# A change to a kernel

A Trainium2 kernel in raw Bass. Each change is traced through the code before it is run; then its result is given, and at the end why.

## The inputs

From the reference program:

~~~python
D_MODEL = 1024
BATCH = 1
SEQ = 512
DEPTH = 1
NSA_HEADS = 8
NSA_KV_HEADS = 2
NSA_GROUP = NSA_HEADS // NSA_KV_HEADS
HEAD_DIM = 64
CMP_BLOCK = 32
CMP_STRIDE = 16
CMP_HIDDEN = 256
SEL_BLOCK = 64
SEL_TOPK = 8
WINDOW = 256
WIN_QBLOCK = 128
FORCE_SCORE = 1.0e4
RET_HEADS = 4
RET_QK_DIM = 64
RET_V_DIM = 128
RET_CHUNK = 128
D_FF = 4 * D_MODEL
ROPE_THETA = 10000.0
EPS = 1e-6
NEG_INF = -1.0e30
NSA_Q_DIM = NSA_HEADS * HEAD_DIM
NSA_KV_DIM = NSA_KV_HEADS * HEAD_DIM
NSA_GATE_DIM = 3 * NSA_HEADS
RET_QK_WIDTH = RET_HEADS * RET_QK_DIM
RET_V_WIDTH = RET_HEADS * RET_V_DIM
MIX_WIDTH = NSA_Q_DIM + RET_V_WIDTH
IN_SIZES = [NSA_Q_DIM, NSA_KV_DIM, NSA_KV_DIM, NSA_KV_DIM, NSA_KV_DIM, NSA_KV_DIM, NSA_KV_DIM,
            NSA_GATE_DIM, RET_QK_WIDTH, RET_QK_WIDTH, RET_V_WIDTH, RET_V_WIDTH]
IN_WIDTH = sum(IN_SIZES)
MLSTM_HEADS = 4
MLSTM_WIDTH = D_MODEL
MLSTM_VDIM = MLSTM_WIDTH // MLSTM_HEADS
MLSTM_QKDIM = MLSTM_VDIM // 2
MLSTM_CONV = 4
MLSTM_CHUNK = 64
def setup_inputs(seed=0):
    out = dict(first_inputs(seed))
    for name, value in second_inputs(seed + 1).items():
        if name != "x":
            out[name + "_2"] = value
    return out
def setup_inputs(seed=0):
    import zlib
    import numpy as np
    out = dict(_drawn_inputs(seed))
    spreads = {}
    factors = {'q_norm_w': 8.0,
     'k_norm_w': 8.0,
     'cmp_pe_k': 30.894,
     'cmp_pe_v': 7.093,
     'ret_norm_w': 3.652}
    for name, (base, spread) in spreads.items():
        noise = np.random.default_rng([zlib.crc32(name.encode()), seed]).standard_normal(out[name].shape)
        drawn = base * np.exp(spread * noise) if base else spread * noise
        out[name] = __import__('jax').numpy.asarray(drawn.astype(out[name].dtype))
    for name, factor in factors.items():
        out[name] = (out[name] * factor).astype(out[name].dtype)
    return out
~~~

## The kernel

This version passes the check below. Parts that the changes do not touch are left out, as marked.

~~~python
import math
from contextlib import ExitStack
import numpy as np
import concourse.bass as bass
from concourse import mybir
F32 = mybir.dt.float32
F32R = mybir.dt.float32r
ALU = mybir.AluOpType
ACT = mybir.ActivationFunctionType
AX = mybir.AxisListType.X
P = 128
S = 512
NT = S // P
D = 1024
DC = D // P
# ... lines 16 to 33 left out
VALUES = {"va": (3, 280, [[0, 1, 2, 3, 4], [5, 6, 7]]), "rv": (4, 512, [[0, 1, 2, 3], [4, 5, 6, 7]])}
# ... lines 35 to 45 left out
    for at, name in ((12, "rv"), (2, "va")):
# ... lines 47 to 87 left out
CON = {}
# ... lines 89 to 104 left out
    put("eps", np.tile([[RMS_EPS, LN_EPS]], (P, 1)))
# ... lines 106 to 120 left out
def build(nc, d, out):
    ctx = ExitStack()
    with ctx:
        sems = {}
        def sem(name):
            if name not in sems:
                sems[name] = ctx.enter_context(nc.semaphore(name))
            return sems[name]
# ... lines 129 to 134 left out
        def at(name, shape, off, dt=F32):
            return nc.alloc_sbuf_tensor_at(name, shape, dt, offset=off)
# ... lines 137 to 149 left out
        offX = region(16384)
        X = at("X", [P, NT, D], offX)
# ... lines 152 to 157 stand in the diff
        st4 = new("st4", [P, NT, 2, 6])
        nmr = new("nmr", [P, NT])
        mv = new("mv", [P, NT, 2])
        sd = new("sd", [P, NT])
        sdx = new("sdx", [P, NT])
        var = new("var", [P, NT])
        tot = new("tot", [P, NT])
        dev = new("dev", [P, NT])
        dd = new("dd", [P, 8])
        AEC = new("AEC", [P, 2, NT, 4])
# ... lines 168 to 176 left out
        ident = c_("ident")
        eps = {"rms": con[:, CON["eps"][0]:CON["eps"][0] + 1], "ln": con[:, CON["eps"][0] + 1:CON["eps"][0] + 2]}
# ... lines 179 to 210 left out
        SUM, MX, NM = (at(n, [P, 64], offS + 256 * i) for i, n in enumerate(("SUM", "MX", "NM")))
# ... lines 212 to 279 left out
        GB = rest("GB", [P, 2, D])
# ... lines 281 to 312 left out
        def full(name):
            pool, b, k = product[name]
            return sem(f"full_{pool}{b}"), k
# ... lines 316 to 324 left out
            def did(self, name):
                self.given[name] = self.given.get(name, 0) + 1
                return self.given[name]
            def due(self, name, k=1):
                self.waited[name] = self.waited.get(name, 0) + k
                return self.waited[name]
        @block.tensor
        def _(pe):
# ... lines 333 to 359 left out
            def gemm_pair(names):
                two = [bank("G") for _ in names]
                for k in range(DC):
                    pe.wait_ge(sem("A_ready"), T.due("A_ready"))
                    for name, (ps, where) in zip(names, two):
                        ins = blocks_of(ps, name, Ahi, Alo, [k])
                        if k == DC - 1:
                            done(ins, name, where)
            def turn(name, srcs, pool="T", width=P, rows=P, cols=P):
                ps, where = bank(pool)
                for i, s in enumerate(srcs):
                    ins = pe.transpose(ps[0:cols, i * width:i * width + rows], s, ident[0:rows, 0:rows])
                done(ins, name, where)
            def normed_rows(s):
                eight = {}
                for i in range(NT):
                    pe.wait_ge(sem("norm_rows"), T.due("norm_rows"))
                    for k in range(DC) if i else (0, 1, 4, 5, 6, 7, 2, 3):
# ... lines 378 to 384 stand in the diff
                g = INDEX[f"{name}.0.0"]
                part = [0]
                def products(ps, q, ks, half, i, k, stop):
                    b = FIRST_BLOCK[g + 2 * half + q] + 4 * (k - ks[0])
# ... lines 389 to 394 left out
                def split_ready(q, ks, half, k):
                    pe.wait_ge(sem("lo_split"), FIRST_BLOCK[g + 2 * half + q] // 4 + k - ks[0] + 1)
# ... lines 397 to 442 left out
            pe.wait_ge(sem("ident_in"), T.due("ident_in", 16))
# ... lines 444 to 450 left out
            def value_runs(name):
                per, cols, split = VALUES[name]
# ... lines 453 to 703 left out
            def run_outputs(half):
# ... lines 705 to 707 left out
                def cols(k):
# ... lines 709 to 824 left out
        def _(act):
            A = Count()
            split = [0]
            def hi_upto(t):
                while split[0] <= min(t, NTILES - 1):
# ... lines 830 to 837 left out
                    act.activation(whi[n % 2][:], raw[n % RAW][:], ACT.Copy).then_inc(sem("hi_split"), 1)
# ... lines 839 to 844 left out
                act.wait_ge(*full(name))
                return bank_of(name)
# ... lines 847 to 862 stand in the diff
                    act.wait_ge(*full(n))
                    ps = bank_of(n)
                    if s < 2:
                        act.activation(Ahi[:, k], ps[:], ACT.Copy, scale=p_(["ln1", "ln2"][s], k))\
                           .then_inc(sem("xT_high"), 1)
                    else:
                        m = (s - 2) * 24 + k
                        act.activation(FN[s][k][:], ps[:], ACT.Identity, scale=mod[:, m + 8:m + 9],
                                       bias=mod[:, m:m + 1]).then_inc(taken(n)[0], 1)
# ... lines 872 to 878 stand in the diff
                    act.wait_ge(sem("mod_ready"), A.due("mod_ready"))
                scaled(s)
            def through(name):
                for half in range(2):
# ... lines 883 to 896 stand in the diff
            def root_of_squares(n):
                if n in NORMED:
# ... lines 899 to 902 left out
                    act.activation(RS[:], ps[:], ACT.Abs_reciprocal_sqrt, bias=eps["rms"]).then_inc(taken(f"ssq_{n}")[0], 1)
            def halves_turned(n):
# ... lines 905 to 910 left out
                for b in range(4):
                    to, fr = 32 * b, 32 * (b ^ 1)
                    ins = act.activation(Fb[r % 2][to:to + 32], F4[r % 4][fr:fr + 32], ACT.Copy)
                ins.then_inc(sem("rot_ready"), 1)
            def branch_values(i):
                act.wait_ge(*full(f"vat{i}"))
                ps = bank_of(f"vat{i}")
                act.activation(VT[:, :, i], ps[:, 0:2 * P].rearrange("p (b c) -> p b c", b=2), ACT.Copy)
                act.activation(GT[:, i], ps[:, 2 * P:2 * P + 24], ACT.Copy).then_inc(taken(f"vat{i}")[0], 1)
            def head_values(i):
                act.wait_ge(*full(f"rvt{i}"))
                act.activation(RV[:, i], bank_of(f"rvt{i}")[:].rearrange("p (h c) -> p h c", h=RET_H), ACT.Copy)\
                   .then_inc(taken(f"rvt{i}")[0], 1)
            def head_spread(h):
                act.wait_ge(sem("rvar_ready"), A.due("rvar_ready"))
                act.activation(sd[:], sd[:], ACT.Sqrt).then_inc(sem("sd_ready"), 1)
            def c_exp(i):
# ... lines 928 to 930 left out
                act.activation(cP[i % 2][:], cS[i % 2][:], ACT.Exp, scale=DH ** -0.5).then_inc(sem("ce_ready"), 1)
# ... lines 932 to 936 left out
            def exps(u):
# ... lines 938 to 941 left out
                act.activation(Pr[u % RING][:, 0:n], sS[u % RING][:, 0:n], ACT.Exp, scale=-1.0,
                                      bias=NM[:, u:u + 1], accum_out=SUM[:, u:u + 1]).then_inc(sem("e_done"), 1)
                act.wait_ge(sem("e_done"), A.did("e_done"))
            for c, n in enumerate(WIN):
# ... lines 946 to 977 left out
                if n in NORMED:
# ... lines 979 to 981 left out
                    act.activation(f[:], ps[:], ACT.Copy).then_inc(taken(n)[0], 1)
                elif n in ROPED:
                    act.activation(f[:], ps[:], ACT.Copy).then_inc(taken(n)[0], 1)
                elif n == "vc":
                    act.activation(VC[:], ps[:], ACT.Copy).then_inc(taken(n)[0], 1)
# ... lines 987 to 1040 left out
            act.activation(sd[:], sd[:], ACT.Sqrt).then_inc(sem("sd_ready"), 1)
# ... lines 1042 to 1123 left out
            def head_decay(h):
                act.wait_ge(sem("nb_ready"), A.due("nb_ready"))
                nb = bank_of(f"nb{h}")
                for j in range(NT):
                    n = S - j * P
                    if n > P:
                        ins = act.activation(E[h % 2][:, TRI[j] + P:TRI[j] + n], nb[:, (j + 1) * P:S], ACT.Exp,
                                             bias=AEC[:, 0, j, h:h + 1])
                    if j == NT - 2:
                        ins.then_inc(taken(f"nb{h}")[0], 1)
                    act.activation(E[h % 2][:, TRI[j]:TRI[j] + P], NBd[:, j, :], ACT.Exp,
                                          bias=AEC[:, 0, j, h:h + 1]).then_inc(sem("e_ready"), 1)
# ... lines 1136 to 1144 left out
                act.activation(sd[:], sd[:], ACT.Sqrt).then_inc(sem("sd_ready"), 1)
                act.wait_ge(sem("sd_ready"), A.did("sd_ready"))
            def head_rows(h):
# ... lines 1148 to 1150 left out
                for i in range(NT):
                    n = f"mn{h}.{i}"
                    act.activation(H[:, i, :], bank_of(n)[:, 0:ML_DV], ACT.Identity, scale=sd[:, i:i + 1],
                                   bias=nmr[:, i:i + 1]).then_inc(taken(n)[0], 1)
# ... lines 1155 to 1173 left out
            for k, name in enumerate(SPILLED + [""]):
# ... lines 1175 to 1179 left out
                if name:
# ... lines 1181 to 1184 left out
                    act.activation(stage[k % 3][:], ps[:], ACT.Sigmoid if kind == "om" else ACT.Identity,
                                   bias=p_(f"b_{kind}", n)).then_inc(taken(name)[0], 1)
# ... lines 1187 to 1189 left out
                if k == 1:
                    act.wait_ge(sem("if_d"), A.due("if_d"))
                    act.activation(gr[0][32:36], gr[0][32:36], ACT.Exp, scale=-1.0).then_inc(sem("act_step"), 1)
                    act.wait_ge(sem("act_step"), A.did("act_step"))
                    act.activation(gr[0][32:36], gr[0][32:36], ACT.Ln, bias=1.0).then_inc(sem("if_a"), 1)
                    act.wait_ge(sem("if_a"), A.did("if_a"))
                if k == 4:
                    act.wait_ge(sem("if_d"), A.due("if_d"))
                    act.activation(gr[0][0:4], IF[32:36], ACT.Copy).then_inc(sem("if_a"), 1)
# ... lines 1199 to 1205 left out
                if k == 10:
                    act.wait_ge(*full("aec"))
                    ps = bank_of("aec")
                    act.activation(AEC[:].rearrange("p a b c -> p (a b c)"), ps[:, 0:32], ACT.Copy).then_inc(taken("aec")[0], 1)
# ... lines 1210 to 1238 left out
            for n in range(DC):
                for x, nm, fn, bias in [(1, "gv", ACT.Copy, None), (2, "gg", ACT.Sigmoid, None),
                                        (0, "md", ACT.Copy, None)]:
# ... lines 1242 to 1247 left out
                    kw = {"bias": p_(bias, n)} if bias else {}
# ... lines 1249 to 1254 left out
            def spread_of(i):
                act.wait_ge(sem("mean_ready"), A.due("mean_ready"))
# ... lines 1257 to 1264 stand in the diff
                root(i + 1, 2)
                normed_row(i, 3)
# ... lines 1267 to 1269 left out
            normed_row(NT - 1, 3)
            scaled(3)
            for g, kg in enumerate(FF2_GROUPS):
                for j in range(kg):
# ... lines 1274 to 1276 left out
                    act.activation(FV[:], ps[:], ACT.Copy).then_inc(taken(f"fv{g}.{j}")[0], 1)
                    ps = take(f"fg{g}.{j}")
                    act.activation(GP[:, 2:2 + S], ps[:], ACT.Copy).then_inc(taken(f"fg{g}.{j}")[0], 1)
# ... lines 1280 to 1286 left out
        def _(pool):
            def low_parts(a, b):
                with pool.Fori(0, (b - a) // 2) as pair:
                    for slot in range(2):
                        pool.wait_ge(sem("hi_split"), pair * 2 + (a + slot + 1))
                        for q in range(4):
                            part = slice(512 * q, 512 * q + 512)
                            pool.tensor_tensor(wlo[slot][:, part], raw[slot][:, part], rd(whi[slot][:, part]),
                                               ALU.subtract).then_inc(sem("lo_split"), 1)
            def low_part(t):
                pool.wait_ge(sem("hi_split"), t + 1)
                for q in range(4):
                    part = slice(512 * q, 512 * q + 512)
                    pool.tensor_tensor(wlo[t % 2][:, part], raw[t % RAW][:, part], rd(whi[t % 2][:, part]),
# ... lines 1301 to 1320 left out
            pool.wait_ge(sem("A_ready"), 3 * DC)
# ... lines 1322 to 1324 left out
                low_part(t + 1)
            t = last_tile(INDEX["mix.1.1"]) + 1
# ... lines 1327 to 1333 stand in the diff
                low_part(t + 1)
            low_parts(a, NTILES - NTILES % 2)
# ... lines 1336 to 1338 left out
        def _(dve):
            v = Count()
            tt, ts, stt = dve.tensor_tensor, dve.tensor_scalar, dve.scalar_tensor_tensor
            def half_stats(i, x):
                dve.bn_stats(st4[:, i, x, :], X[:, i, x * S:(x + 1) * S]).then_inc(sem("dve_step"), 1)
                dve.wait_ge(sem("dve_step"), v.did("dve_step"))
            def row_stats(i, rms):
                ins = dve.bn_aggr(mv[:, i, :], st4[:, i].rearrange("p a b -> p (a b)"))
                if rms:
                    ins.then_inc(sem("dve_step"), 1)
                    dve.wait_ge(sem("dve_step"), v.did("dve_step"))
# ... lines 1350 to 1364 stand in the diff
                    if s < 2:
                        dve.wait_ge(sem("xT_high"), v.due("xT_high"))
                        stt(Alo[:, k], bank_of(n)[:], p_(["ln1", "ln2"][s], k), rd(Ahi[:, k]), ALU.mult, ALU.subtract)\
                            .then_inc(taken(n)[0], 1)
                        dve.wait_ge(*taken(n))
                        dve.sem_inc(sem("A_ready"), 1)
# ... lines 1371 to 1374 left out
            def add_token(name, half, i, gain=None, alpha=None):
                n = f"{name}.{half}t{i}"
                dve.wait_ge(*full(n))
                ps = bank_of(n)
                x = X[:, i, half * S:(half + 1) * S]
                if gain is None:
                    if alpha is None:
                        ins = tt(x, x, ps[:], ALU.add)
                    else:
                        ins = stt(x, x, alpha, ps[:], ALU.mult, ALU.add)
                    ins.then_inc(taken(n)[0], 1)
                    dve.wait_ge(*taken(n))
                else:
                    t = G8[2]
                    tt(t[:], ps[:], gain[:, half * S:(half + 1) * S], ALU.mult).then_inc(taken(n)[0], 1)
# ... lines 1390 to 1392 left out
                    else:
                        ins = stt(x, x, alpha, t[:], ALU.mult, ALU.add)
                    ins.then_inc(sem("dve_step"), 1)
                    dve.wait_ge(sem("dve_step"), v.did("dve_step"))
# ... lines 1397 to 1406 left out
                dve.tensor_copy(hi, f).then_inc(sem("dve_step"), 1)
                dve.wait_ge(sem("dve_step"), v.did("dve_step"))
                tt(lo, f, rd(hi), ALU.subtract).then_inc(sem(name), 1)
                dve.wait_ge(sem(name), v.did(name))
            dve.memset(dd[:, 3:4], RMS_EPS)
            dve.memset(dev[:, 0:1], 1.0).then_inc(sem("seed_ready"), 1)
            for i in range(NT):
                dve.wait_ge(sem(f"x_in{i}"), 16)
# ... lines 1415 to 1423 stand in the diff
                dve.wait_ge(*taken(f"ssq_{n}"))
                w = p_("qn") if n[0] == "q" else p_("kn", ["kc", "ks", "kw"].index(n))
                f = F4[ROPED.index(n) % 4]
                stt(f[:], f[:], w, RS[:], ALU.mult, ALU.mult).then_inc(sem("rope_in"), 1)
                dve.wait_ge(sem("rope_in"), v.did("rope_in"))
                dve.sem_inc(sem("rs_used"), 1)
# ... lines 1430 to 1437 left out
                tt(o, f[:], rope[:, 0], ALU.mult).then_inc(sem("dve_step"), 1)
                dve.wait_ge(sem("rot_ready"), r + 1)
                tt(turned_[:], turned_[:], rope[:, 1], ALU.mult).then_inc(sem("dve_step"), 1)
                v.did("dve_step")
                dve.wait_ge(sem("dve_step"), v.did("dve_step"))
                tt(o, o, turned_[:], ALU.add).then_inc(sem("roped"), 1)
                dve.wait_ge(sem("roped"), v.did("roped"))
            def blocks_of(w):
                src, pe_ = ((kc2, "pek"), (vc2, "pev"))[w]
                view = src[:].rearrange("p g (n l) -> p l g n", l=16)
                for half in range(2):
# ... lines 1449 to 1473 left out
                dve.tensor_reduce(m8[0][:], c[:], AX, ALU.max).then_inc(sem("dve_step"), 1)
                dve.wait_ge(sem("dve_step"), v.did("dve_step"))
                tt(c[:], c[:], m8[0][:].unsqueeze(2).to_broadcast([P, HEADS, NCMP_PAD]), ALU.subtract).then_inc(sem("cs_ready"), 1)
                dve.wait_ge(sem("cs_ready"), v.did("cs_ready"))
            def cmp_probs(i):
# ... lines 1479 to 1481 left out
                dve.tensor_reduce(m8[1][:], c[:], AX, ALU.add).then_inc(sem("dve_step"), 1)
                dve.wait_ge(sem("dve_step"), v.did("dve_step"))
                dve.reciprocal(m8[2][:], m8[1][:]).then_inc(sem("dve_step"), 1)
                dve.wait_ge(sem("dve_step"), v.did("dve_step"))
                tt(m8[3][:], m8[2][:], GT[:, i, 0:8], ALU.mult)
                tt(c[:], c[:], m1, ALU.mult).then_inc(sem("dve_step"), 1)
                dve.wait_ge(sem("dve_step"), v.did("dve_step"))
                tt(c[:], c[:], m8[3][:].unsqueeze(2).to_broadcast([P, HEADS, NCMP_PAD]), ALU.mult).then_inc(sem("cp_ready"), 1)
                dve.wait_ge(sem("cp_ready"), v.did("cp_ready"))
            def decayed(k):
                for j in range(NT):
                    for h in (2 * k, 2 * k + 1):
# ... lines 1494 to 1500 left out
                        dve.sem_inc(sem("rw_ready"), 1)
# ... lines 1502 to 1514 left out
                dve.bn_stats(st4[:, NT - 1, 0, :], ps[:, (NT - 1) * P:]).then_inc(sem("dve_step"), 1)
                dve.wait_ge(sem("dve_step"), v.did("dve_step"))
                for i in range(NT - 1):
                    dve.bn_aggr(mv[:, i, :], st4[:, i, 0, :])
                dve.bn_aggr(mv[:, NT - 1, :], st4[:, NT - 1, 0, :]).then_inc(sem("dve_step"), 1)
                dve.wait_ge(sem("dve_step"), v.did("dve_step"))
                ts(sd[:], mv[:, :, 1], RMS_EPS, None, ALU.add).then_inc(sem("rvar_ready"), 1)
                dve.wait_ge(sem("rvar_ready"), v.did("rvar_ready"))
                dve.wait_ge(sem("sd_ready"), v.due("sd_ready"))
                dve.reciprocal(sd[:], sd[:]).then_inc(sem("dve_step"), 1)
                dve.wait_ge(sem("dve_step"), v.did("dve_step"))
# ... lines 1526 to 1549 left out
            for c in range(3, 13):
# ... lines 1551 to 1553 left out
                else:
                    dve.wait_ge(*taken(n))
                    dve.sem_inc(sem("rope_in"), 1)
# ... lines 1557 to 1591 left out
            def inverse(u):
                dve.wait_ge(sem("e_done"), u + 2)
                dve.reciprocal(MX[:, u:u + 2], SUM[:, u:u + 2]).then_inc(sem("inverse_ready"), 1)
# ... lines 1595 to 1602 left out
            def mixed(i):
# ... lines 1604 to 1606 left out
                cols = slice(i * P, (i + 1) * P)
                dve.tensor_copy(Bhi[:, 0:4, cols], o4).then_inc(sem("dve_step"), 1)
                dve.wait_ge(sem("dve_step"), v.did("dve_step"))
                tt(Blo[:, 0:4, cols], o4, rd(Bhi[:, 0:4, cols]), ALU.subtract).then_inc(taken(f"o{i}")[0], 1)
# ... lines 1611 to 1620 left out
            for c in range(4):
                dve.sem_inc(sem("B_ready"), 1)
# ... lines 1623 to 1631 left out
            dve.sem_inc(sem("mix_done"), 1)
            def rows_of(name, s):
                for i in range(NT):
                    add_token(name, 0, i)
                    half_stats(i, 0)
                for i in range(NT):
# ... lines 1638 to 1644 stand in the diff
            ada = [0]
            def ada_tile():
                t = ada[0]
# ... lines 1648 to 1659 left out
            def s5_angles():
                dve.wait_ge(sem("s5_a"), v.due("s5_a"))
                tt(c16(1), lre, c16(0), ALU.mult).then_inc(sem("dve_step"), 1)
                dve.wait_ge(sem("dve_step"), v.did("dve_step"))
                tt(c16(2), lim, c16(0), ALU.mult).then_inc(sem("s5_d"), 1)
                dve.wait_ge(sem("s5_d"), v.did("s5_d"))
                ts(c16(8), c16(2), 1.0 / (2 * math.pi), ROUND, ALU.mult, ALU.add).then_inc(sem("dve_step"), 1)
                dve.wait_ge(sem("dve_step"), v.did("dve_step"))
                ts(c16(8), c16(8), ROUND, None, ALU.subtract).then_inc(sem("dve_step"), 1)
                dve.wait_ge(sem("dve_step"), v.did("dve_step"))
# ... lines 1670 to 1672 left out
                for k in (c1, c2, c3):
                    stt(c16(2), c16(8), -k, c16(2), ALU.mult, ALU.add).then_inc(sem("dve_step"), 1)
                    dve.wait_ge(sem("dve_step"), v.did("dve_step"))
                ts(c16(5), c16(2), math.pi - 1e-6, -math.pi + 1e-6, ALU.min, ALU.max).then_inc(sem("dve_step"), 1)
                dve.wait_ge(sem("dve_step"), v.did("dve_step"))
                stt(c16(6), c16(5), -1.0, c16(5), ALU.mult, ALU.max).then_inc(sem("dve_step"), 1)
                dve.wait_ge(sem("dve_step"), v.did("dve_step"))
                ts(c16(6), c16(6), -1.0, math.pi / 2, ALU.mult, ALU.add).then_inc(sem("s5_d"), 1)
                dve.wait_ge(sem("s5_d"), v.did("s5_d"))
            def s5_factors():
                dve.wait_ge(sem("s5_a"), v.due("s5_a", 3))
                tt(ar1, mag, co, ALU.mult).then_inc(sem("dve_step"), 1)
                dve.wait_ge(sem("dve_step"), v.did("dve_step"))
                ts(ar1, ar1, 1.0, None, ALU.subtract).then_inc(sem("dve_step"), 1)
                dve.wait_ge(sem("dve_step"), v.did("dve_step"))
                tt(ai, mag, si, ALU.mult).then_inc(sem("dve_step"), 1)
                dve.wait_ge(sem("dve_step"), v.did("dve_step"))
                tt(den, lre, lre, ALU.mult).then_inc(sem("dve_step"), 1)
                dve.wait_ge(sem("dve_step"), v.did("dve_step"))
                tt(t1, lim, lim, ALU.mult).then_inc(sem("dve_step"), 1)
                dve.wait_ge(sem("dve_step"), v.did("dve_step"))
                tt(den, den, t1, ALU.add).then_inc(sem("dve_step"), 1)
                dve.wait_ge(sem("dve_step"), v.did("dve_step"))
                dve.reciprocal(den, den).then_inc(sem("dve_step"), 1)
                dve.wait_ge(sem("dve_step"), v.did("dve_step"))
                for z, (a, b_, op) in ((zr, (ar1, ai, ALU.add)), (zi, (ai, ar1, ALU.subtract))):
                    tt(t1, a, lre, ALU.mult).then_inc(sem("dve_step"), 1)
                    dve.wait_ge(sem("dve_step"), v.did("dve_step"))
                    tt(t2, b_, lim, ALU.mult).then_inc(sem("dve_step"), 1)
                    dve.wait_ge(sem("dve_step"), v.did("dve_step"))
                    tt(z, t1, t2, op).then_inc(sem("dve_step"), 1)
                    dve.wait_ge(sem("dve_step"), v.did("dve_step"))
                    tt(z, z, den, ALU.mult).then_inc(sem("dve_step"), 1)
                    dve.wait_ge(sem("dve_step"), v.did("dve_step"))
                dve.tensor_copy(pw[:, 0, 0], co).then_inc(sem("dve_step"), 1)
                dve.wait_ge(sem("dve_step"), v.did("dve_step"))
                dve.tensor_copy(pw[:, 0, 1], si).then_inc(sem("dve_step"), 1)
                dve.wait_ge(sem("dve_step"), v.did("dve_step"))
            def s5_squares(m0, m1):
                for m in range(m0, m1):
                    tt(t1, pw[:, m, 0], pw[:, m, 0], ALU.mult).then_inc(sem("dve_step"), 1)
                    dve.wait_ge(sem("dve_step"), v.did("dve_step"))
                    tt(t2, pw[:, m, 1], pw[:, m, 1], ALU.mult).then_inc(sem("dve_step"), 1)
                    dve.wait_ge(sem("dve_step"), v.did("dve_step"))
                    tt(pw[:, m + 1, 0], t1, t2, ALU.subtract).then_inc(sem("dve_step"), 1)
                    dve.wait_ge(sem("dve_step"), v.did("dve_step"))
                    tt(t1, pw[:, m, 0], pw[:, m, 1], ALU.mult).then_inc(sem("dve_step"), 1)
                    dve.wait_ge(sem("dve_step"), v.did("dve_step"))
                    ts(pw[:, m + 1, 1], t1, 2.0, None, ALU.mult).then_inc(sem("dve_step"), 1)
                    dve.wait_ge(sem("dve_step"), v.did("dve_step"))
            def step():
                return sem("dve_step"), v.did("dve_step")
# ... lines 1725 to 1734 left out
                    tt(w_, a_i, q_r, ALU.mult).then_inc(sem("dve_step"), 1)
                    dve.wait_ge(*step())
                    tt(o_r, o_r, u, ALU.subtract)
                    tt(o_i, o_i, w_, ALU.add).then_inc(sem("dve_step"), 1)
# ... lines 1739 to 1742 left out
                tt(apw[:, 1, 1, :], mag, si, ALU.mult).then_inc(sem("dve_step"), 1)
# ... lines 1744 to 1749 left out
                    tt(dst, src, src, ALU.mult).then_inc(sem("dve_step"), 1)
                    dve.wait_ge(*step())
                dve.tensor_copy(dec[:], t1.unsqueeze(2).to_broadcast([P, S5_PAIRS, RUN])).then_inc(sem("dve_step"), 1)
# ... lines 1753 to 1755 left out
                dve.memset(stab[:, :, 0:1], 0.0).then_inc(sem("dve_step"), 1)
# ... lines 1757 to 1762 left out
                tt(b1, bri[0][:], zib, ALU.mult).then_inc(sem("dve_step"), 1)
# ... lines 1764 to 1994 left out
            def weighted(h):
                for j in range(NT):
# ... lines 1997 to 2003 left out
                    dve.sem_inc(sem("mw_ready"), 1)
            def values_out(h):
                for i in range(NT):
# ... lines 2007 to 2009 left out
                    ts(dd[:, i:i + 1], den_, -1.0, AEC[:, 1, i, h:h + 1], ALU.mult, ALU.max).then_inc(sem("dve_step"), 1)
# ... lines 2011 to 2015 left out
                dve.reciprocal(dd[:, 4:8], dd[:, 4:8]).then_inc(sem("dve_step"), 1)
# ... lines 2017 to 2019 left out
                dve.bn_aggr(mv[:, NT - 1, :], st4[:, NT - 1, 0, :]).then_inc(sem("dve_step"), 1)
                dve.wait_ge(sem("dve_step"), v.did("dve_step"))
                tt(sd[:], mv[:, :, 1], dd[:, 4:8], ALU.mult).then_inc(sem("dve_step"), 1)
                dve.wait_ge(sem("dve_step"), v.did("dve_step"))
                tt(sd[:], sd[:], dd[:, 4:8], ALU.mult).then_inc(sem("dve_step"), 1)
                dve.wait_ge(sem("dve_step"), v.did("dve_step"))
                ts(sd[:], sd[:], LN_EPS, None, ALU.add).then_inc(sem("rvar_ready"), 1)
                dve.wait_ge(sem("rvar_ready"), v.did("rvar_ready"))
                dve.wait_ge(sem("sd_ready"), v.due("sd_ready"))
                dve.reciprocal(sd[:], sd[:]).then_inc(sem("dve_step"), 1)
                dve.wait_ge(sem("dve_step"), v.did("dve_step"))
                tt(sd[:], sd[:], dd[:, 4:8], ALU.mult).then_inc(sem("dve_step"), 1)
                dve.wait_ge(sem("dve_step"), v.did("dve_step"))
                stt(nmr[:], mv[:, :, 0], -1.0, sd[:], ALU.mult, ALU.mult).then_inc(sem("hf_ready"), 1)
                dve.wait_ge(sem("hf_ready"), v.did("hf_ready"))
            def head_out(h):
                dve.wait_ge(sem(f"so_in{h % 2}"), v.due(f"so_in{h % 2}", 32))
                for c in range(2):
# ... lines 2038 to 2040 left out
                    stt(Fb[c][:], ps[:], p_("mg", k), SO[h % 2][:, c], ALU.mult, ALU.mult).then_inc(taken(f"hT{h}.{c}")[0], 1)
                    dve.wait_ge(*taken(f"hT{h}.{c}"))
                    dve.sem_inc(sem("hf_out"), 1)
                dve.sem_inc(sem("so_used"), 1)
# ... lines 2045 to 2068 left out
            dve.sem_inc(sem("heads_done"), 1)
            for n in range(DC):
# ... lines 2071 to 2080 left out
                dve.sem_inc(sem("g8_free"), 1)
# ... lines 2082 to 2084 left out
                if n >= 5:
                    gate_tile(n - 5, [0] if n < 7 else [1], G1b)
            def centred(i):
# ... lines 2088 to 2112 stand in the diff
            for i in range(NT):
                add_token("mix", 0, i, None, ALPHA)
                half_stats(i, 0)
            dve.wait_ge(sem("gb_in"), v.due("gb_in", 32))
            for i in range(NT):
# ... lines 2118 to 2130 stand in the diff
            for g, kg in enumerate(FF2_GROUPS):
                for j in range(kg):
                    k = g * 8 + j
                    dve.wait_ge(*taken(f"fg{g}.{j}"))
                    ts(FG[:], GP[:, 0:S], p_("fcw", 3 * k), p_("fcb", k), ALU.mult, ALU.add).then_inc(sem("dve_step"), 1)
                    dve.wait_ge(sem("dve_step"), v.did("dve_step"))
                    stt(FG[:], GP[:, 1:1 + S], p_("fcw", 3 * k + 1), FG[:], ALU.mult, ALU.add).then_inc(sem("dve_step"), 1)
                    dve.wait_ge(sem("dve_step"), v.did("dve_step"))
                    stt(FG[:], GP[:, 2:2 + S], p_("fcw", 3 * k + 2), FG[:], ALU.mult, ALU.add).then_inc(sem("fc_ready"), 1)
# ... lines 2140 to 2144 left out
                    dve.sem_inc(sem("fb_done"), 1)
# ... lines 2146 to 2155 left out
                for i in range(NT):
                    add_token(f"fd{g}", 1, i, G2b if g < 2 else None, ALPHA if g == 0 else None)
                    if g == 2:
# ... lines 2159 to 2165 stand in the diff
            L = Count()
            def tiles(a, b):
                pairs = (b - a) // 2
# ... lines 2169 to 2183 left out
            for i in range(NT):
                sp.dma_start(X[:, i, :], xv[i]).then_inc(sem(f"x_in{i}"), 16)
                if i == 0:
                    sp.dma_start(ident, d["con"][:, 0:P]).then_inc(sem("ident_in"), 16)
            tiles(0, 1)
            sp.dma_start(par[:], d["par"]).then_inc(sem("par_in"), 16)
            tiles(1, 2)
# ... lines 2191 to 2197 stand in the diff
            sp.wait_ge(*taken("vc"))
            sp.wait_ge(sem("roped"), 1)
            for t, src in ((kc2, K[:, 0]), (vc2, VC[:])):
# ... lines 2201 to 2212 left out
            for i in range(NT):
                sp.dma_start(X[:, i, :], xv[i]).then_inc(sem("x_again"), 16)
            n_out = last_tile(INDEX["wout.1.1"]) + 2
            tiles(n_win, n_out)
            sp.wait_ge(sem("mix_done"), L.due("mix_done"))
            sp.dma_start(cB[:], d["c"].partition_broadcast(P)).then_inc(sem("cB_in"), 16)
            for k in range(DC):
                sp.wait_ge(*full(f"xT1.{k}"))
            sp.dma_start(wif[:], d["wif"].rearrange("p (k n) -> p k n", k=DC)).then_inc(sem("wif_in"), 16)
# ... lines 2222 to 2249 left out
            sp.wait_ge(sem("u_out"), L.due("u_out", 64))
# ... lines 2251 to 2253 left out
            sp.wait_ge(sem("krows_ready"), L.due("krows_ready"))
# ... lines 2255 to 2265 left out
            sp.wait_ge(sem("y_out"), L.due("y_out", 16 * STEPS))
# ... lines 2267 to 2287 left out
            sp.wait_ge(sem("heads_done"), L.due("heads_done"))
            n_mix = last_tile(INDEX["mix.1.1"]) + 2
            for n in range(DC):
# ... lines 2291 to 2294 left out
                if n == 2:
                    sp.wait_ge(sem("gain_out"), L.due("gain_out", 32))
                    sp.dma_start(G1b[:], gain_rows[0].partition_broadcast(P)).then_inc(sem("gain_in"), 16)
                elif n in (3, 4):
                    sp.dma_start(GB[:, n - 3], d[("ln1g", "ln1b")[n - 3]].partition_broadcast(P))\
                      .then_inc(sem("gb_in"), 16)
            tiles(n_heads + DC, n_mix)
            sp.wait_ge(sem("gb_used"), L.due("gb_used"))
            for x, nm in enumerate(("ln2g", "ln2b")):
                sp.dma_start(GB[:, x], d[nm].partition_broadcast(P)).then_inc(sem("gb_in"), 16)
            tiles(n_mix, n_mix + 2)
            for k in range(DC):
                sp.wait_ge(*full(f"xT3.{k}"))
# ... lines 2308 to 2317 stand in the diff
    part = {n: w["w_in"][:, off[i]:off[i + 1]] for i, n in enumerate(
        ["q", "kc", "vc", "ks", "vs", "kw", "vw", "gate", "rq", "rk", "rv", "rg"])}
# ... lines 2320 to 2322 left out
    heads = w["w_out"][0:512].reshape(GROUPS, REP, DH, D).transpose(1, 0, 2, 3).reshape(512, D)
    mixed_rows = np.concatenate([heads, w["w_out"][512:]], 0)
    def cols(a, n):
        return a[:, n * P:(n + 1) * P]
    def of(name):
        head, _, rest_ = name.partition(".")
        if head in VALUES:
            out_ = []
            for k in VALUES[head][2][int(rest_)]:
                rows = slice(k * P, (k + 1) * P)
                if head == "va":
                    out_ += [part["vs"][rows], part["vw"][rows],
                             np.concatenate([part["gate"][rows], np.zeros((P, P - 24), np.float32)], 1)]
                else:
                    out_ += [part["rv"][rows, h * P:(h + 1) * P] for h in range(RET_H)]
            out_ += [np.zeros((P, P), np.float32)] * (TILE_BLOCKS - len(out_))
            return np.concatenate(out_, 0)
        if name in ("kc", "vc", "ks", "kw"):
            return part[name]
# ... lines 2342 to 2349 left out
        if name[:2] in ("wo", "dn", "mi", "fd"):
            base, half, q = name.split(".")
            half, ks = int(half), token_pieces(6 if base == "fd2" else 8, int(half))[int(q)]
# ... lines 2353 to 2381 left out
def lay_out(inputs):
# ... lines 2383 to 2391 left out
    cols = {
# ... lines 2393 to 2444 left out
~~~

## The check

Each version is built for the chip and then run in the instruction-level simulator with its race detector on. The run must end, and the outputs must be finite and agree with the reference within bounds. A version can fail by a data race, a semaphore race, a deadlock, NaN or inf, wrong values, a read of memory that it has not written, or a refusal by the build. The simulator fills memory that was never written with NaN and refuses most reads of bytes that still belong to an earlier tile.

## Change 1, to the kernel above

~~~diff
--- before.py
+++ after.py
@@ -152,6 +152,7 @@
         offY = region(16384)
         Y = at("Y", [P, DC, S], offY)
         N = at("N", [P, NT, D], offY)
+        DG = at("DG", [P, NT, P], offY)
         con = new("con", [P, NCON])
         par = new("par", [P, NPAR])
         mod = new("mod", [P, 48])
@@ -378,7 +379,13 @@
                         if i == 0:
                             eight[k] = bank("GGOOTTTT"[k])
                         ps, where = eight[k]
-                        ins = pe.transpose(ps[:, i * P:(i + 1) * P], N[:, i, k * P:(k + 1) * P], ident)
+                        if s < 2:
+                            ins = pe.matmul(ps[:, i * P:(i + 1) * P], X[:, i, k * P:(k + 1) * P], DG[:, i, :],
+                                            start=True, stop=True)
+                        else:
+                            if i == NT - 1 and k == DC // 2:
+                                pe.wait_ge(sem("norm_end"), T.due("norm_end"))
+                            ins = pe.transpose(ps[:, i * P:(i + 1) * P], N[:, i, k * P:(k + 1) * P], ident)
                         if i == NT - 1:
                             done(ins, f"xT{s}.{k}", where)
             def token_gemm(name, hi, lo, kn, ready, before=None, by_rows=False):
@@ -847,16 +854,16 @@
             def root(i, s):
                 act.wait_ge(sem("var_ready"), A.due("var_ready"))
                 v_, e_ = (var[:, i:i + 1], "rms") if s < 2 else (mv[:, i, 1:2], "ln")
-                act.activation(sdx[:, i:i + 1], v_, ACT.Sqrt, bias=eps[e_] if s else dd[:, 3:4])\
+                act.activation(sdx[:, i:i + 1], v_, ACT.Abs_reciprocal_sqrt, bias=eps[e_] if s else dd[:, 3:4])\
                    .then_inc(sem("sd_ready"), 1)
+            def row_diagonal(i):
+                act.wait_ge(sem("sd_ready"), A.did("sd_ready"))
+                act.activation(DG[:, i, :], ident, ACT.Copy, scale=sdx[:, i:i + 1]).then_inc(sem("norm_rows"), 1)
             def normed_row(i, s):
                 act.wait_ge(sem("rstd_ready"), A.due("rstd_ready"))
-                if s < 2:
-                    ins = act.activation(N[:, i, :], X[:, i, :], ACT.Copy, scale=sd[:, i:i + 1])
-                else:
-                    ins = act.activation(N[:, i, :], X[:, i, :], ACT.Identity, scale=sd[:, i:i + 1],
-                                         bias=nmr[:, i:i + 1])
-                ins.then_inc(sem("norm_rows"), 1)
+                cols = slice(0, D if i < NT - 1 else D // 2)
+                act.activation(N[:, i, cols], X[:, i, cols], ACT.Identity, scale=(sdx if s == 2 else sd)[:, i:i + 1],
+                               bias=nmr[:, i:i + 1]).then_inc(sem("norm_rows"), 1)
             def scaled(s):
                 for k in range(DC):
                     n = f"xT{s}.{k}"
@@ -872,7 +879,10 @@
             def normed_out(s, more=None):
                 for i in range(NT):
                     root(i, s)
-                    normed_row(i, s)
+                    if s < 2:
+                        row_diagonal(i)
+                    else:
+                        normed_row(i, s)
                     if i == 0:
                         hi_upto(more)
                 if s == 2:
@@ -883,14 +893,13 @@
                     for q in range(2):
                         hi_upto(last_tile(INDEX[f"{name}.{half}.{q}"]))
             act.wait_ge(sem("seed_ready"), A.due("seed_ready"))
-            act.activation(tot[:, 0:1], dev[:, 0:1], ACT.Sqrt)
+            act.activation(tot[:, 0:1], dev[:, 0:1], ACT.Abs_reciprocal_sqrt)
+            act.wait_ge(sem("ident_in"), A.due("ident_in", 16))
             for i in range(NT):
                 root(i, 0)
-                if i:
-                    normed_row(i - 1, 0)
+                row_diagonal(i)
                 if i == 2:
                     hi_upto(0)
-            normed_row(NT - 1, 0)
             act.wait_ge(sem("par_in"), A.due("par_in", 16))
             scaled(0)
             act.wait_ge(sem("con_in"), A.due("con_in", 16))
@@ -1257,8 +1266,8 @@
                 act.activation(N[:, i, :], X[:, i, :], ACT.Square, bias=tot[:, i:i + 1],
                                accum_out=dev[:, i:i + 1]).then_inc(sem("dev_ready"), 1)
                 act.wait_ge(sem("dev_ready"), A.did("dev_ready"))
-                act.activation(sdx[:, i:i + 1], dev[:, i:i + 1], ACT.Sqrt, scale=1.0 / D, bias=eps["ln"])\
-                   .then_inc(sem("sd_ready"), 1)
+                act.activation(sd[:, i:i + 1], dev[:, i:i + 1], ACT.Abs_reciprocal_sqrt, scale=1.0 / D,
+                               bias=eps["ln"]).then_inc(sem("sd_ready"), 1)
             root(0, 2)
             for i in range(NT - 1):
                 spread_of(i)
@@ -1327,7 +1336,7 @@
             low_parts(a, t - t % 2)
             if t % 2:
                 low_part(t - 1)
-            pool.wait_ge(sem("x_final"), NT)
+            pool.wait_ge(sem("second_scaled"), 1)
             low_part(t)
             a = t + 1 + (t + 1) % 2
             if a > t + 1:
@@ -1350,15 +1359,15 @@
                     ins = stt(var[:, i:i + 1], mv[:, i, 0:1], mv[:, i, 0:1], mv[:, i, 1:2], ALU.mult, ALU.add)
                 ins.then_inc(sem("var_ready"), 1)
                 dve.wait_ge(sem("var_ready"), v.did("var_ready"))
-            def row_scale(i, rms):
+            def row_offset(i):
                 dve.wait_ge(sem("sd_ready"), v.due("sd_ready"))
-                ins = dve.reciprocal(sd[:, i:i + 1], sdx[:, i:i + 1])
-                if not rms:
-                    ins.then_inc(sem("dve_step"), 1)
-                    dve.wait_ge(sem("dve_step"), v.did("dve_step"))
-                    ins = stt(nmr[:, i:i + 1], mv[:, i, 0:1], -1.0, sd[:, i:i + 1], ALU.mult, ALU.mult)
-                ins.then_inc(sem("rstd_ready"), 1)
+                stt(nmr[:, i:i + 1], mv[:, i, 0:1], -1.0, sdx[:, i:i + 1], ALU.mult, ALU.mult)\
+                    .then_inc(sem("rstd_ready"), 1)
                 dve.wait_ge(sem("rstd_ready"), v.did("rstd_ready"))
+            def row_end(scale):
+                i = NT - 1
+                ts(N[:, i, S:], X[:, i, S:], scale[:, i:i + 1], nmr[:, i:i + 1], ALU.mult, ALU.add)\
+                    .then_inc(sem("norm_end"), 1)
             def all_parts(s):
                 for k in range(DC):
                     n = f"xT{s}.{k}"
@@ -1415,9 +1424,7 @@
                 half_stats(i, 0)
                 half_stats(i, 1)
                 row_stats(i, True)
-                if i:
-                    row_scale(i - 1, True)
-            row_scale(NT - 1, True)
+                v.due("sd_ready")
             dve.wait_ge(sem("par_in"), v.due("par_in", 16))
             all_parts(0)
             def normed(n):
@@ -1638,7 +1645,12 @@
                     add_token(name, 1, i)
                     half_stats(i, 1)
                     row_stats(i, s < 2)
-                    row_scale(i, s < 2)
+                    if s == 2:
+                        row_offset(i)
+                    else:
+                        v.due("sd_ready")
+                if s == 2:
+                    row_end(sdx)
                 all_parts(s)
             dve.wait_ge(sem("x_again"), v.due("x_again", 64))
             rows_of("wout", 1)
@@ -2088,25 +2100,21 @@
                 x = X[:, i, :]
                 stt(x, x, mv[:, i, 0:1], GB[:, 0], ALU.subtract, ALU.mult).then_inc(sem("dve_step"), 1)
                 dve.wait_ge(sem("dve_step"), v.did("dve_step"))
-            def inverse_root(i):
-                dve.wait_ge(sem("sd_ready"), v.due("sd_ready"))
-                dve.reciprocal(sd[:, i:i + 1], sdx[:, i:i + 1]).then_inc(sem("dve_step"), 1)
-                dve.wait_ge(sem("dve_step"), v.did("dve_step"))
             def gained(i):
                 x = X[:, i, :]
-                stt(x, x, sd[:, i:i + 1], GB[:, 1], ALU.mult, ALU.add).then_inc(sem("x_final"), 1)
-                dve.wait_ge(sem("x_final"), v.did("x_final"))
+                for part in (slice(0, S), slice(S, D)) if i == NT - 1 else (slice(0, D),):
+                    stt(x[:, part], x[:, part], sdx[:, i:i + 1], GB[:, 1, part], ALU.mult, ALU.add)\
+                        .then_inc(sem("x_final"), 1)
+                    dve.wait_ge(sem("x_final"), v.did("x_final"))
             def again(i):
                 x = X[:, i, :]
-                dve.scalar_tensor_tensor(x, x, sd[:, i:i + 1], GB[:, 1], ALU.mult, ALU.add,
+                dve.scalar_tensor_tensor(x, x, sdx[:, i:i + 1], GB[:, 1], ALU.mult, ALU.add,
                                          accum_out=tot[:, i:i + 1]).then_inc(sem("x_final"), 1)
                 dve.wait_ge(sem("x_final"), v.did("x_final"))
                 ts(tot[:, i:i + 1], tot[:, i:i + 1], -1.0 / D, None, ALU.mult).then_inc(sem("mean_ready"), 1)
                 dve.wait_ge(sem("mean_ready"), v.did("mean_ready"))
             def again_scale(i):
                 dve.wait_ge(sem("sd_ready"), v.due("sd_ready"))
-                dve.reciprocal(sd[:, i:i + 1], sdx[:, i:i + 1]).then_inc(sem("dve_step"), 1)
-                dve.wait_ge(sem("dve_step"), v.did("dve_step"))
                 tt(nmr[:, i:i + 1], tot[:, i:i + 1], sd[:, i:i + 1], ALU.mult).then_inc(sem("rstd_ready"), 1)
                 dve.wait_ge(sem("rstd_ready"), v.did("rstd_ready"))
             gate_tile(3, [1], G1b)
@@ -2118,13 +2126,15 @@
                 add_token("mix", 1, i, None, ALPHA)
                 half_stats(i, 1)
                 row_stats(i, False)
+                centred(i)
                 if i:
                     again_scale(i - 1)
-                centred(i)
-                inverse_root(i)
+                dve.wait_ge(sem("sd_ready"), v.due("sd_ready"))
                 again(i)
             dve.sem_inc(sem("gb_used"), 1)
             again_scale(NT - 1)
+            row_end(sd)
+            dve.sem_inc(sem("second_scaled"), 1)
             all_parts(3)
             dve.memset(GP[:, 0:2], 0.0).then_inc(sem("dve_step"), 1)
             dve.wait_ge(sem("dve_step"), v.did("dve_step"))
@@ -2159,7 +2169,7 @@
                         half_stats(i, 1)
                         row_stats(i, False)
                         centred(i)
-                        inverse_root(i)
+                        dve.wait_ge(sem("sd_ready"), v.due("sd_ready"))
                         gained(i)
         @block.sync
         def _(sp):
@@ -2191,7 +2201,8 @@
             sp.dma_start(con[:, P:NCON], d["con"][:, P:NCON]).then_inc(sem("con_in"), 16)
             sp.dma_start(w1[0][:], d["w1k"].rearrange("p (a b) -> p a b", a=16)).then_inc(sem("w1_in"), 16)
             tiles(2, 3)
-            sp.wait_ge(sem("norm_rows"), L.due("norm_rows", NT))
+            for k in range(DC):
+                sp.wait_ge(*full(f"xT0.{k}"))
             sp.dma_start(rope[:], d["rope"].rearrange("p (a b) -> p a b", a=2)).then_inc(sem("rope_tab"), 16)
             tiles(3, 4)
             sp.dma_start(w1[1][:], d["w1v"].rearrange("p (a b) -> p a b", a=16)).then_inc(sem("w1_in"), 16)
@@ -2308,10 +2319,14 @@
             sp.dma_start(G2b[:], gain_rows[1].partition_broadcast(P)).then_inc(sem("gain_in"), 16)
             tiles(n_mix + 2, NTILES)
             ov = out.rearrange("(i p) n -> i p n", p=P)
-            for i in range(NT):
+            for i in range(NT - 1):
                 sp.wait_ge(sem("x_final"), NT + i + 1)
                 sp.dma_start(ov[i], X[:, i, :]).then_inc(sem("out_done"), 16)
-            sp.wait_ge(sem("out_done"), 16 * NT)
+            for half in range(2):
+                cols = slice(half * S, half * S + S)
+                sp.wait_ge(sem("x_final"), 2 * NT + half)
+                sp.dma_start(ov[NT - 1][:, cols], X[:, NT - 1, cols]).then_inc(sem("out_done"), 16)
+            sp.wait_ge(sem("out_done"), 16 * (NT + 1))
 def stream_weights(w):
     sizes = [512] + [128] * 6 + [24, 256, 256, 512, 512]
     off = np.concatenate([[0], np.cumsum(sizes)])
~~~

### Trace

1. The diff, hunk by hunk.
- `DG` [128, 4, 128] fp32 is added at `offY`, over `N` and `Y`.
- PE: for s < 2 the transpose of `N` becomes a matmul of `X` with `DG`. For s >= 2 a `norm_end` wait is added at i = 3, k = 4.
- ACT `root` now gives the reciprocal root in `sdx`. `row_diagonal` is new. `normed_row` is for s >= 2 only and writes half of row 3.
- `normed_out` and the s = 0 opening call `row_diagonal`. ACT waits on `ident_in`.
- `spread_of` writes `sd` instead of `sdx`.
- Pool waits on `second_scaled` instead of `x_final`.
- DVE: `row_scale` becomes `row_offset`, and `row_end` is new. Reciprocals are removed, and `gained` splits row 3.
- SP: the rope load waits on `full` of xT0.k, and the last output row goes out in two halves.

2. Does the new matmul compute the same thing? `pe.matmul(ps[:, i*P:(i+1)*P], X[:, i, k*P:(k+1)*P], DG[:, i, :], start=True, stop=True)` gives X-block transposed times diag(rstd), that is [features, tokens] with each token scaled. Operands are fp32 in SBUF and the output is 128 columns of one bank. Four such matmuls share a bank, each with the first flag. The Trainium skill's PSUM page says that flag clears bits and keeps data, and nothing accumulates across these columns, so the values stand.

3. Who writes `X` and `ident` before the new reads? At s = 0, DVE waits on `x_in{i}`, computes statistics and raises `var_ready`. ACT waits on that and raises `norm_rows`, and PE waits on `norm_rows`. ACT reads `ident` after `A.due("ident_in", 16)` = 16. Both reads are ordered.

4. Can rope land on bytes that PE still reads? SP now waits on every `full` xT0.k. Each is raised by the i = 3 matmul, and the TensorE page has matmuls completing in program order. That covers PE's reads of `X` and `DG`. Whether left-out SP lines use `norm_rows` again is not visible.

5. `x_final`: `again` gives 4. `gained` gives 1 for each of rows 0 to 2 (5, 6, 7) and 2 for row 3 (8, 9). SP waits on 5, 6, 7, then 2*4+0 = 8 and 2*4+1 = 9. There are five output DMAs, so `out_done` reaches 80 = 16*(NT+1). The counts agree.

6. DVE's `sd_ready` order in the s = 3 loop: ACT issues root 0, spread 0, root 1, spread 1, and so on. DVE takes root 0 at i = 0. At i = 1 `again_scale(0)` takes spread 0 and the following wait takes root 1. The last take is spread 3. For s = 0 and s = 1 the bare `v.due("sd_ready")` counts four each, so DVE's later targets remain exact. `again` reads `sdx`, and `again_scale` and `normed_row(i, 3)` read `sd`, as written.

7. `row_end`: it reads `nmr` after `rstd_ready` was waited on, and its scale after a DVE `sd_ready` wait. In s = 3, `spread_of(3)` writes all of `N[:, 3]`, but `again_scale(3)` waits on its later `sd` write, so `row_end` overwrites afterwards. PE waits for `norm_end` 1 at s = 2 and 2 at s = 3, before k = 4, whose columns start at 512. Pointer scalars are both [P, 1] fp32. Ordered.

8. `second_scaled` is raised by `dve.sem_inc` without waiting for `row_end`. Does Pool then touch its bytes? `low_part` uses `raw`, `whi` and `wlo`, and neither `N` nor `X` by name. PE's own order for `N` comes from `norm_end`. No printed line makes this a conflict.

9. ACT now reads its own fresh result: `root` writes `sdx[:, i:i + 1]` with `.then_inc(sem("sd_ready"), 1)`, then `row_diagonal` runs `act.wait_ge(sem("sd_ready"), A.did("sd_ready"))` and takes `scale=sdx[:, i:i + 1]`. Does that wait name the increment just issued? `did` counts only its own calls: `self.given[name] = self.given.get(name, 0) + 1`. At s = 0 the increments are 1, 2, 3, 4 and the targets are 1, 2, 3, 4, which is exact.

10. What raises `sd_ready` between s = 0 and s = 1? `head_spread` ends with `act.activation(sd[:], sd[:], ACT.Sqrt).then_inc(sem("sd_ready"), 1)` and holds no `did`. The same statement stands at block level after the window code, again with no printed `did`. DVE takes these through `v.due("sd_ready")` in the retention statistics, which come before `mix_done` and `rows_of("wout", 1)`. So R >= 1 such increments precede s = 1.

11. By hand for s = 1: the semaphore holds 4 + R. Row 0's root makes 5 + R, but `did` returns 5, already met by a retention increment. Row 1 needs 6 + R and waits on 6. Row 3 needs 8 + R and waits on 8. With R = 4, row 0 should wait on 9 and waits on 5. Each wait passes before its own root has finished.

12. Does anything else order the two ACT instructions? DVE no longer answers: for s = 1 it only counts `v.due("sd_ready")` and sends no `rstd_ready`. Between `root(i, 1)` and `row_diagonal(i)` there is no other wait. The same kernel places explicit waits on such steps, for instance the `act_step` wait between Exp and Ln on `gr[0]`. The VectorE page records a ScalarE accumulator output being read stale as the next operation's scale when no semaphore stands between, and strict FIFO issue does not close that. So the write and read of `sdx[:, i]` are unordered.

13. Could left-out lines hold the missing `did` calls? Lines 1042 onward and the callers of `head_spread` are not shown. The only printed `did` on this name in unchanged ACT code is in the later mLSTM step, after a Sqrt whose consumer is DVE. A short count there would have been harmless to the passing version.

14. Weighing: output counts, `norm_end`, the rope wait and the matmul values close. The one open fault is the under-counted self-wait at s = 1, which holds on every schedule given R >= 1 and no hidden `did`. A low target cannot hang. The forecast is that the race detector reports a data race on `sdx` between `root(0, 1)` and `row_diagonal(0)`. The remaining doubt is the unseen lines.

Verdict before the run: it fails with a data race (chance of passing: 24 in 100).

### Result

The version failed with a data race.

~~~text
RaceCondition: Single-core race (core 0)
READ(sdx_70) without proper synchronization with prior op WRITE(sdx_70) which is Activation instruction #239, but this READ is only synchronized with Activation instructions through #238.
Prior Instruction I-8639 : ACT Activation wait:S[var_ready]>=5 out=[dt.float32@sdx_70_set:[[4, 128], [1, 1]]] in=[dt.float32@var_71_set:[[4, 128], [1, 1]], dt.float32@con_63_set+896:[[898, 128], [1, 1]], 1, 0] func=ActivationFunctionType.Abs_reciprocal_sqrt  update:S[sd_ready]++1
Current Instruction I-8641 : ACT Activation wait:S[sd_ready]>=5 out=[dt.float32@DG_62_set:[[512, 128], [1, 128]]] in=[dt.float32@con_63_set:[[898, 128], [1, 128]], 0, dt.float32@sdx_70_set:[[4, 128], [1, 1]], 0] func=ActivationFunctionType.Copy  update:S[norm_rows]++1
~~~

## Trying a fix

Step 11 found it: I-8639 is `root(0, 1)` (`var_ready` >= 5), I-8641 its `row_diagonal`, whose `sd_ready` target of 5 the retention increments already meet. Reciprocal roots for s < 2 need their own semaphore; the mLSTM self-wait guards no ACT read, as step 13 says.

~~~diff
--- before.py
+++ after.py
@@ -856,7 +856,7 @@
                 v_, e_ = (var[:, i:i + 1], "rms") if s < 2 else (mv[:, i, 1:2], "ln")
                 act.activation(sdx[:, i:i + 1], v_, ACT.Abs_reciprocal_sqrt, bias=eps[e_] if s else dd[:, 3:4])\
-                   .then_inc(sem("sd_ready"), 1)
+                   .then_inc(sem("root_ready" if s < 2 else "sd_ready"), 1)
             def row_diagonal(i):
-                act.wait_ge(sem("sd_ready"), A.did("sd_ready"))
+                act.wait_ge(sem("root_ready"), A.did("root_ready"))
                 act.activation(DG[:, i, :], ident, ACT.Copy, scale=sdx[:, i:i + 1]).then_inc(sem("norm_rows"), 1)
             def normed_row(i, s):
@@ -1425,5 +1425,4 @@
                 half_stats(i, 1)
                 row_stats(i, True)
-                v.due("sd_ready")
             dve.wait_ge(sem("par_in"), v.due("par_in", 16))
             all_parts(0)
@@ -1648,6 +1647,4 @@
                     if s == 2:
                         row_offset(i)
-                    else:
-                        v.due("sd_ready")
                 if s == 2:
                     row_end(sdx)
~~~

Only the eight roots of s < 2 raise `root_ready`, and each `row_diagonal` waits on the count just given, 1 to 8. `sd_ready` loses those eight increments, and DVE drops the eight matching `v.due` calls, so its later targets stay exact. The risks are one more semaphore, an absolute `sd_ready` count in a left-out line, and a second race that the first one hid, for instance around `row_end` on `N`. Chance of passing: 77 in 100.

The patched version passed the check.

The run confirms the cause and that the patch cures the fault: a separate semaphore makes each target exact, and nothing of the change is given up. The patched version was not run on a chip. The mLSTM `A.did("sd_ready")` still counts too low and is another place to mend. That it "guards no ACT read" rests on left-out lines: `head_rows` reads `scale=sd[:, i:i + 1]` on ACT, likely after DVE's `hf_ready`.

## Why change 1 failed

Rule, from the code and the message: a wait proves an instruction done only if its target cannot be met before that instruction is done.

Formerly `row_scale` on DVE used `due`, which counted every `sd_ready`, and ACT then waited on `rstd_ready`.

A chip would likely suffer (not run): the VectorE page measured a ScalarE accumulator output read stale as the next operation's scale without a semaphore; `sdx` is a plain output.

The trace in hindsight. Steps 9 to 12 decided it, and they hold.

Step 13's doubt is settled for the lines before s = 1: a target of 5 leaves no room for a hidden `did` there. R = 4 in step 11 was an example resting on left-out callers; only R >= 1 was needed, and the missing order agrees with that. Step 8 rested partly on unprinted lines; the patched version keeps that `second_scaled` increment, and the check accepted it.

To carry over. When a change makes an engine wait on its own increment of a shared semaphore, list every other increment of that semaphore that can come before the engine's own and check that the waiter's counter includes them, on later passes as well as the first. An uncounted increment that is ordered after the wait, or after the increments that the wait counts, does no harm.
